# Moving the FFN mid-activation transposes from the tensor engine and PSUM to 32×32 block transposes on the vector engine

A Trainium2 kernel in raw Bass, reviewed for correctness before it was run.

## The reference

~~~python
import jax, jax.numpy as jnp
from jax import lax
import numpy as np
D_MODEL = 2048
BATCH = 1
SEQ = 256
DEPTH = 2
N_MIXERS = 2
HEAD_DIM = 128
MIX_WIDTH = D_MODEL
N_MEM_HEADS = 4
N_MIX_HEADS = (MIX_WIDTH - N_MEM_HEADS * HEAD_DIM) // HEAD_DIM
N_KV_GROUPS = 2
HEADS_PER_GROUP = N_MIX_HEADS // N_KV_GROUPS
N_MEM = 256
Q_BLOCK = 128
CMP_LEN = 32
CMP_STRIDE = 16
CMP_HIDDEN = 2 * HEAD_DIM
SEL_BLOCK = 64
N_SEL = 16
WINDOW = 512
N_BRANCH = 3
D_FF = 5632
CONV_WIDTH = 3
ROPE_THETA = 10000.0
NORM_EPS = 1e-6
SB_COLS = 3 * N_MIX_HEADS * HEAD_DIM + N_MEM_HEADS * HEAD_DIM
NSA_COLS = (N_MIX_HEADS * HEAD_DIM + 6 * N_KV_GROUPS * HEAD_DIM
            + N_BRANCH * N_MIX_HEADS + N_MEM_HEADS * HEAD_DIM)
kernel_name = "hybrid_stickbreak_nsa_memory_convffn"
def rmsnorm(x, g):
    xf = x.astype(jnp.float32)
    y = xf * lax.rsqrt(jnp.mean(xf * xf, axis=-1, keepdims=True) + NORM_EPS)
    return (y * g.astype(jnp.float32)).astype(x.dtype)
def rope_tables(positions):
    inv_freq = jnp.power(ROPE_THETA, -jnp.arange(0, HEAD_DIM, 2, dtype=jnp.float32) / HEAD_DIM)
    ang = positions.astype(jnp.float32)[..., None] * inv_freq
    return jnp.cos(ang)[:, :, None, :], jnp.sin(ang)[:, :, None, :]
def apply_rope(u, cos, sin):
    uf = u.astype(jnp.float32)
    u1, u2 = uf[..., :HEAD_DIM // 2], uf[..., HEAD_DIM // 2:]
    return jnp.concatenate([u1 * cos - u2 * sin, u2 * cos + u1 * sin], axis=-1).astype(u.dtype)
def masked_softmax(s, mask):
    s = jnp.where(mask, s, -jnp.inf)
    m = jnp.max(s, axis=-1, keepdims=True)
    m = jnp.where(jnp.isfinite(m), m, 0.0)
    e = jnp.exp(s - m)
    return e / jnp.maximum(jnp.sum(e, axis=-1, keepdims=True), 1e-30)
def split_cols(a, sizes):
    outs, start = [], 0
    for n in sizes:
        outs.append(a[..., start:start + n])
        start += n
    return outs
def stick_breaking_attention(q, k, v):
    B, S, H, Dh = q.shape
    scale = Dh ** -0.5
    outs = []
    for blk in range(S // Q_BLOCK):
        end = (blk + 1) * Q_BLOCK
        qb = q[:, blk * Q_BLOCK:end]
        kp, vp = k[:, :end], v[:, :end]
        z = jnp.einsum('bthd,bshd->bhts', qb, kp).astype(jnp.float32) * scale
        t_pos = blk * Q_BLOCK + jnp.arange(Q_BLOCK)
        mask = jnp.arange(end)[None, :] < t_pos[:, None]
        log_keep = jnp.where(mask, jax.nn.log_sigmoid(-z), 0.0)
        log_keep_between = lax.cumsum(log_keep, axis=3, reverse=True) - log_keep
        a = jnp.where(mask, jnp.exp(jax.nn.log_sigmoid(z) + log_keep_between), 0.0)
        outs.append(jnp.einsum('bhts,bshd->bthd', a.astype(v.dtype), vp))
    return jnp.concatenate(outs, axis=1)
def stick_breaking_mixer(h, w_in):
    B, S, _ = h.shape
    q, k, v, q_mem = split_cols(h @ w_in, [N_MIX_HEADS * HEAD_DIM] * 3 + [N_MEM_HEADS * HEAD_DIM])
    shp = (B, S, N_MIX_HEADS, HEAD_DIM)
    o = stick_breaking_attention(q.reshape(shp), k.reshape(shp), v.reshape(shp))
    return o.reshape(B, S, N_MIX_HEADS * HEAD_DIM), q_mem
def compress(u, pe, w1, w2):
    B, S, G, Dh = u.shape
    ch = u.reshape(B, S // CMP_STRIDE, CMP_STRIDE, G, Dh)
    blk = jnp.concatenate([ch[:, :-1], ch[:, 1:]], axis=2) + pe[:, None, :]
    nc = blk.shape[1]
    flat = blk.transpose(0, 1, 3, 2, 4).reshape(B, nc, G, CMP_LEN * Dh)
    return jax.nn.silu(flat @ w1) @ w2
def overlap_matrix(nc, ns):
    c0 = jnp.arange(nc)[:, None] * CMP_STRIDE
    s0 = jnp.arange(ns)[None, :] * SEL_BLOCK
    ov = jnp.minimum(c0 + CMP_LEN, s0 + SEL_BLOCK) - jnp.maximum(c0, s0)
    return jnp.maximum(ov, 0).astype(jnp.float32) / CMP_STRIDE
def nsa_mixer(h, w_in, pe, w1, w2, cos, sin):
    B, S, _ = h.shape
    G, HPG, Dh = N_KV_GROUPS, HEADS_PER_GROUP, HEAD_DIM
    kvw = G * Dh
    q, kc, vc, ks, vs, kw, vw, g_logit, q_mem = split_cols(
        h @ w_in, [N_MIX_HEADS * Dh] + [kvw] * 6 + [N_BRANCH * N_MIX_HEADS, N_MEM_HEADS * Dh])
    q = apply_rope(q.reshape(B, S, N_MIX_HEADS, Dh), cos, sin)
    kc = apply_rope(kc.reshape(B, S, G, Dh), cos, sin)
    ks = apply_rope(ks.reshape(B, S, G, Dh), cos, sin)
    kw = apply_rope(kw.reshape(B, S, G, Dh), cos, sin)
    vc, vs, vw = (u.reshape(B, S, G, Dh) for u in (vc, vs, vw))
    gates = jax.nn.sigmoid(g_logit.astype(jnp.float32)).reshape(B, S, N_MIX_HEADS, N_BRANCH)
    scale = Dh ** -0.5
    t = jnp.arange(S)
    qg = q.reshape(B, S, G, HPG, Dh)
    k_cmp = compress(kc, pe[0], w1[0], w2[0])
    v_cmp = compress(vc, pe[1], w1[1], w2[1])
    nc = k_cmp.shape[1]
    s_c = jnp.einsum('btghd,bcgd->bghtc', qg, k_cmp).astype(jnp.float32) * scale
    c_end = jnp.arange(nc) * CMP_STRIDE + CMP_LEN - 1
    p_c = masked_softmax(s_c, c_end[None, :] <= t[:, None])
    o_cmp = jnp.einsum('bghtc,bcgd->btghd', p_c.astype(v_cmp.dtype), v_cmp)
    ns = S // SEL_BLOCK
    imp = jnp.einsum('bghtc,cj->bgtj', p_c, overlap_matrix(nc, ns))
    cur = t // SEL_BLOCK
    jb = jnp.arange(ns)[None, :]
    valid = jb <= cur[:, None]
    forced = (jb == 0) | (jb == cur[:, None]) | (jb == cur[:, None] - 1)
    score = jnp.where(forced, jnp.inf, jnp.where(valid, imp, -jnp.inf))
    n_sel = min(N_SEL, ns)
    _, idx = lax.top_k(score, n_sel)
    sel_ok = idx <= cur[None, None, :, None]
    ks_blocks = ks.reshape(B, ns, SEL_BLOCK, G, Dh).transpose(0, 3, 1, 2, 4)
    vs_blocks = vs.reshape(B, ns, SEL_BLOCK, G, Dh).transpose(0, 3, 1, 2, 4)
    pad = ((0, 0), (WINDOW, 0), (0, 0), (0, 0))
    kw_pad, vw_pad = jnp.pad(kw, pad), jnp.pad(vw, pad)
    gather_blocks = jax.vmap(jax.vmap(lambda kb, ib: kb[ib]))
    nqb = S // Q_BLOCK
    q_blocks = jnp.moveaxis(qg.reshape(B, nqb, Q_BLOCK, G, HPG, Dh), 1, 0)
    idx_blocks = jnp.moveaxis(idx.reshape(B, G, nqb, Q_BLOCK, n_sel), 2, 0)
    ok_blocks = jnp.moveaxis(sel_ok.reshape(B, G, nqb, Q_BLOCK, n_sel), 2, 0)
    def query_block(args):
        qb, idxb, okb, bi = args
        tq = bi * Q_BLOCK + jnp.arange(Q_BLOCK)
        kg = gather_blocks(ks_blocks, idxb)
        vg = gather_blocks(vs_blocks, idxb).reshape(B, G, Q_BLOCK, n_sel * SEL_BLOCK, Dh)
        s_s = jnp.einsum('btghd,bgtnkd->bghtnk', qb, kg).astype(jnp.float32) * scale
        s_s = s_s.reshape(B, G, HPG, Q_BLOCK, n_sel * SEL_BLOCK)
        tok = idxb[..., None] * SEL_BLOCK + jnp.arange(SEL_BLOCK)
        m_s = okb[..., None] & (tok <= tq[None, None, :, None, None])
        p_s = masked_softmax(s_s, m_s.reshape(B, G, 1, Q_BLOCK, n_sel * SEL_BLOCK))
        o_s = jnp.einsum('bghtm,bgtmd->btghd', p_s.astype(vg.dtype), vg)
        kwin = lax.dynamic_slice_in_dim(kw_pad, bi * Q_BLOCK, Q_BLOCK + WINDOW, axis=1)
        vwin = lax.dynamic_slice_in_dim(vw_pad, bi * Q_BLOCK, Q_BLOCK + WINDOW, axis=1)
        kp = bi * Q_BLOCK - WINDOW + jnp.arange(Q_BLOCK + WINDOW)
        m_w = (kp[None, :] <= tq[:, None]) & (kp[None, :] > tq[:, None] - WINDOW) & (kp[None, :] >= 0)
        s_w = jnp.einsum('btghd,bsgd->bghts', qb, kwin).astype(jnp.float32) * scale
        p_w = masked_softmax(s_w, m_w)
        o_w = jnp.einsum('bghts,bsgd->btghd', p_w.astype(vwin.dtype), vwin)
        return o_s, o_w
    o_sel, o_win = lax.map(query_block, (q_blocks, idx_blocks, ok_blocks, jnp.arange(nqb)))
    shp = (B, S, N_MIX_HEADS, Dh)
    o_sel = jnp.moveaxis(o_sel, 0, 1).reshape(shp)
    o_win = jnp.moveaxis(o_win, 0, 1).reshape(shp)
    o = (gates[..., 0:1] * o_cmp.reshape(shp) + gates[..., 1:2] * o_sel
         + gates[..., 2:3] * o_win).astype(h.dtype)
    return o.reshape(B, S, N_MIX_HEADS * Dh), q_mem
def memory_attention(q_mem, mem_n, w_kv):
    B, S, _ = q_mem.shape
    km, vm = split_cols(mem_n @ w_kv, [N_MEM_HEADS * HEAD_DIM] * 2)
    q = q_mem.reshape(B, S, N_MEM_HEADS, HEAD_DIM)
    km = km.reshape(B, -1, N_MEM_HEADS, HEAD_DIM)
    vm = vm.reshape(B, -1, N_MEM_HEADS, HEAD_DIM)
    s = jnp.einsum('bthd,bmhd->bhtm', q, km).astype(jnp.float32) * HEAD_DIM ** -0.5
    p = jax.nn.softmax(s, axis=-1)
    return jnp.einsum('bhtm,bmhd->bthd', p.astype(vm.dtype), vm).reshape(B, S, N_MEM_HEADS * HEAD_DIM)
def conv_ffn(h, w_gate, w_up, conv_w, conv_b, w_down):
    S = h.shape[1]
    g_pre = h @ w_gate
    gp = jnp.pad(g_pre, ((0, 0), (CONV_WIDTH - 1, 0), (0, 0)))
    gc = conv_b
    for k in range(CONV_WIDTH):
        gc = gc + gp[:, k:k + S] * conv_w[k]
    return (jax.nn.silu(gc) * (h @ w_up)) @ w_down
def setup_inputs(seed: int = 0) -> dict:
    key = jax.random.key(seed)
    ks = jax.random.split(key, 16)
    f32 = jnp.float32
    n_sb = len(range(0, DEPTH, N_MIXERS))
    n_nsa = len(range(1, DEPTH, N_MIXERS))
    def normal(k, shape, scale):
        return jax.random.normal(k, shape, f32) * scale
    positions = (jax.random.randint(ks[2], (BATCH, 1), 0, 4096, dtype=jnp.int32)
                 + jnp.arange(SEQ, dtype=jnp.int32)[None, :])
    return {
        "x": normal(ks[0], (BATCH, SEQ, D_MODEL), 1.0),
        "mem": normal(ks[1], (BATCH, N_MEM, D_MODEL), 1.0),
        "positions": positions,
        "norm_g": 1.0 + normal(ks[3], (DEPTH, 5, D_MODEL), 0.05),
        "w_in_sb": normal(ks[4], (n_sb, D_MODEL, SB_COLS), D_MODEL ** -0.5),
        "w_in_nsa": normal(ks[5], (n_nsa, D_MODEL, NSA_COLS), D_MODEL ** -0.5),
        "cmp_pe": normal(ks[6], (n_nsa, 2, CMP_LEN, HEAD_DIM), 0.1),
        "cmp_w1": normal(ks[7], (n_nsa, 2, CMP_LEN * HEAD_DIM, CMP_HIDDEN), (CMP_LEN * HEAD_DIM) ** -0.5),
        "cmp_w2": normal(ks[8], (n_nsa, 2, CMP_HIDDEN, HEAD_DIM), CMP_HIDDEN ** -0.5),
        "w_mem_kv": normal(ks[9], (DEPTH, D_MODEL, 2 * N_MEM_HEADS * HEAD_DIM), D_MODEL ** -0.5),
        "w_o": normal(ks[10], (DEPTH, MIX_WIDTH, D_MODEL), MIX_WIDTH ** -0.5),
        "w_ffn_gate": normal(ks[11], (DEPTH, D_MODEL, D_FF), D_MODEL ** -0.5),
        "w_ffn_up": normal(ks[12], (DEPTH, D_MODEL, D_FF), D_MODEL ** -0.5),
        "ffn_conv_w": normal(ks[13], (DEPTH, CONV_WIDTH, D_FF), CONV_WIDTH ** -0.5),
        "ffn_conv_b": normal(ks[14], (DEPTH, D_FF), 0.01),
        "w_ffn_down": normal(ks[15], (DEPTH, D_FF, D_MODEL), D_FF ** -0.5),
    }
def reference(x, mem, positions, norm_g, w_in_sb, w_in_nsa, cmp_pe, cmp_w1, cmp_w2,
              w_mem_kv, w_o, w_ffn_gate, w_ffn_up, ffn_conv_w, ffn_conv_b, w_ffn_down):
    cos, sin = rope_tables(positions)
    for i in range(DEPTH):
        j = i // N_MIXERS
        h = rmsnorm(x, norm_g[i, 0])
        if i % N_MIXERS == 0:
            o_mix, q_mem = stick_breaking_mixer(h, w_in_sb[j])
        else:
            o_mix, q_mem = nsa_mixer(h, w_in_nsa[j], cmp_pe[j], cmp_w1[j], cmp_w2[j], cos, sin)
        o_mem = memory_attention(q_mem, rmsnorm(mem, norm_g[i, 4]), w_mem_kv[i])
        attn = jnp.concatenate([o_mix, o_mem], axis=-1) @ w_o[i]
        x = x + rmsnorm(attn, norm_g[i, 1])
        h = rmsnorm(x, norm_g[i, 2])
        f = conv_ffn(h, w_ffn_gate[i], w_ffn_up[i], ffn_conv_w[i], ffn_conv_b[i], w_ffn_down[i])
        x = x + rmsnorm(f, norm_g[i, 3])
    return x
_drawn_inputs = setup_inputs
def setup_inputs(seed=0):
    import zlib
    import numpy as np
    out = dict(_drawn_inputs(seed))
    spreads = {}
    factors = {'ffn_conv_b': 7.036}
    for name, (base, spread) in spreads.items():
        noise = np.random.default_rng([zlib.crc32(name.encode()), seed]).standard_normal(out[name].shape)
        drawn = base * np.exp(spread * noise) if base else spread * noise
        out[name] = __import__('jax').numpy.asarray(drawn.astype(out[name].dtype))
    for name, factor in factors.items():
        out[name] = (out[name] * factor).astype(out[name].dtype)
    return out
~~~

## The kernel before

This version passed the check below.

Parts that the change does not touch are left out, as marked.

~~~python
import itertools
from contextlib import ExitStack
import numpy as np
import concourse.bass as bass
from concourse import mybir
F32 = mybir.dt.float32
F32R = mybir.dt.float32r
BF16 = mybir.dt.bfloat16
I32 = mybir.dt.int32
ACT = mybir.ActivationFunctionType
ALU = mybir.AluOpType
AX_X = mybir.AxisListType.X
P = 128
T = 256
D = 2048
DT = D // P
DFF = 5632
FT = DFF // P
W = 512
HEADS, MEM_HEADS, GROUPS = 12, 4, 2
HPG = HEADS // GROUPS
CMP_STRIDE, CMP_LEN = 16, 32
NC = T // CMP_STRIDE - 1
SCALE = P ** -0.5
EPS = 1e-6
NEG = -1e30
GUARD = -1e29
RING = 4
LEAD = 3
PAIRS = DFF // W
MAGIC = 1.5 * 2.0 ** 23
TWO_PI_PARTS = (6.28125, 1.93500518798828125e-3, 3.01991598e-7)
C_IDENT, C_NEGL, C_NEGONES, C_FREQ = 0, P, 2 * P, 3 * P
C_SEL = 3 * P + P // 2
C_ONES, C_EPS, C_HALFPI = (C_SEL + 2 * NC + k for k in (0, 2, 3))
C_PERM = C_SEL + 2 * NC + 4
C_COLS = C_PERM + 2 * P
M_IDENT, M_STICK, M_CAUSAL, M_CMP = 0, P, 2 * P, 3 * P
M_COLS = 3 * P + 2 * CMP_STRIDE
# ... lines 40 to 67 left out
def schedule():
# ... lines 69 to 122 left out
    at, do = s.at, s.do
    def stage(name, turn, dest, banks=(6, 7), rope=0, scale="h"):
        k = len(s.staged)
        s.staged.append((name, banks, dest, rope, scale))
# ... lines 127 to 172 left out
    for j in range(8):
        do(8 + j, "turnx", 0, j, on="pe act dve")
    for c in range(4):
        do(at("qm0", c), "xsq", 0, c, on="act")
# ... lines 177 to 184 left out
    for g in range(MEM_HEADS):
        t = at("q0", 3) + 4 * g
        do(t, "memA", g, on="pe act dve")
        do(t + 2, "memB", g, on="pe act")
        do(t + 3, "memC", g, on="pe dve")
    heads = [at("v0", 6) + 6 * h for h in range(8)] + [at("v2", 6) + 3 * h for h in range(4)]
    for h, t in enumerate(heads):
        do(t, "stickA", h, on="pe act dve")
        do(t + 2, "stickB", h, on="pe act")
        do(t + 3, "stickC", h, on="pe dve")
    at_once = [0, 0, 1, 2, 3, 4, 5, 6]
    post(0, [f"o0{c}" for c in range(4)], at_once)
    def ffn_steps(l):
        def evacuate(name, tick):
            k = len(s.staged)
            s.staged.append((name, None, "ffn", 0, "p"))
            do(tick, "evac", k, on="act")
        for i in range(PAIRS):
            n = PAIRS * l + i
            g = at(f"g{l}.{i}") + (3 if i == 0 else 0)
            for part in range(2):
                do(g + part, "taps", n, part, on="sp")
            evacuate(f"g{l}.{i}", g)
            do(g + 8, "shift", n, on="sp")
            for part in range(6):
                do(g + 3 + part, "conv", n, part, on="dve")
            do(g + 9, "silu", n, on="act")
            evacuate(f"u{l}.{i}", g + 10)
            do(g + 11, "gateup", n, on="dve")
            do(g + 12, "turnmid", n, on="pe")
            do(g + 13, "midhi", n, on="act")
            do(g + 14, "midlo", n, on="dve")
        post(2 * l + 1, [f"d{l}{c}" for c in range(4)], range(5, 13) if l == 0 else None)
    ffn_steps(0)
    for q in range(4):
        do(at("d02", 2 * q), "load_mem", 1, q, on="sp")
    for j in range(8):
        do(at("d03", 9 + j), "feed_mem", 1, j, on="act dve")
    do(at("mem1k", 5), "small1", on="sp")
    stage("mem1k", at("mem1v", 5), "km", scale="m")
    keep("mem1v", "vm", scale="m")
    do(at("mem1k", 6), "angles", on="pool")
    do(at("mem1v", 4), "angles", on="act")
    stage("kcvc", at("kskw", 3), "kcvc", rope=2)
    do(at("gates"), "gates", on="act")
    do(at("kskw", 1), "gatesT", on="pe act dve")
    do(at("kskw", 4), "windows", 0, on="act dve")
    do(at("kskw", 6), "windows", 1, on="act dve")
    stage("kskw", at("vsvw", 3), "kskw", rope=4)
    keep("vsvw", "vsvw")
    stage("qm1", at("qa", 2), "qm")
    for k in range(2):
        do(at(f"cmp{k}"), "hidden", k, on="act")
        do(at(f"cmp{k}") + 1, "hidT", k, on="pe act dve")
        do(at(f"cmp{k}") + 2, "cmp", k, on="pe dve")
    stage("qa", at("qb", 3), "q0", rope=4)
    stage("qb", at("qc", 3), "q1", rope=4)
    stage("qc", at("qc") + 4, "q2", rope=4)
    base = at("qa", 4)
    for g in range(MEM_HEADS):
        t = [at("qa", 4), at("qa", 6), at("qb", 0), at("qb", 2)][g]
        do(t, "memA", 4 + g, on="pe act dve")
        do(t + 2, "memB", 4 + g, on="pe act")
        do(t + 3, "memC", 4 + g, on="pe dve")
    base = at("qb", 4)
    for h in range(HEADS):
        t = base + 2 * h
        do(t, "nsaA", h, on="pe dve act")
        do(t + 1, "nsaS", h, on="dve")
        do(t + 2, "nsaB", h, on="pe act dve")
        do(t + 3, "nsaC", h, on="pe dve")
    post(2, [f"o1{c}" for c in range(4)], at_once)
    ffn_steps(1)
    rank = {"nsaB": 0, "memB": 1, "nsaC": 2, "memC": 3, "stickC": 4, "stickB": 5, "nsaA": 10, "nsaS": 10,
            "memA": 10, "stickA": 10, "rope": 11}
    for e in ("pe", "act", "dve"):
# ... lines 261 to 263 left out
PLAN = schedule()
def build(nc, A):
    with ExitStack() as ctx:
        def sb(name, shape, dt=F32, stack=ctx):
            return stack.enter_context(nc.sbuf_tensor(name, shape, dt))
        def sem(name):
            return ctx.enter_context(nc.semaphore(name))
# ... lines 271 to 332 left out
        B = [ctx.enter_context(nc.psum_tensor(f"bank{b}", [P, W], F32)) for b in range(8)]
# ... lines 334 to 374 left out
        SMALL = 16 * 2
        L1_LOADS = 16 * 3
        TICKS = len(PLAN.pieces)
        APART = {t: name for name in ("o03", "o13", "d13") for t in PLAN.chunks[name].ticks[-RING:]}
        NORMS = [0, 2, 3, 5, 7]
        FEED_GAIN = [(0, 0), (0, 2), (1, 0), (1, 2)]
        ROPED = [k for k, v in enumerate(PLAN.staged) if v[3]]
        PARTS = {k: sum(v[3] for v in PLAN.staged[:k + 1]) for k in ROPED}
        COPIED = [k for k, v in enumerate(PLAN.staged) if v[2] != "ffn"]
        FFN = [k for k, v in enumerate(PLAN.staged) if v[2] == "ffn"]
# ... lines 385 to 406 left out
        def _(sp_):
# ... lines 408 to 418 left out
            def load_mem(l, q):
                if l:
                    sp_.wait_ge(mf_done, 2 * PAIRS)
                    sp_.wait_ge(piece_done, PLAN.at(f"u0.{PAIRS - 1}") + 1)
                if (l, q) == (0, 0):
# ... lines 424 to 432 left out
            def small1():
                sp_.wait_ge(piece_done, PLAN.at("d03") + 1)
                sp_.dma_start(pos[:], A["positions"]).then_inc(s_l1, 16)
                sp_.dma_start(w2[:], A["cmp_w2"]).then_inc(s_l1, 16)
                sp_.dma_start(pe[:], A["cmp_pe"]).then_inc(s_l1, 16)
            def taps_row(n, part):
                l, i = divmod(n, PAIRS)
# ... lines 440 to 462 left out
        def _(pe_):
            mm, tr = nc.tensor.matmul, nc.tensor.transpose
            bank_read = {}
            def take(b, by, value):
                if b in bank_read:
                    pe_.wait_ge(*bank_read[b])
# ... lines 469 to 482 left out
            def wide(c, p, n):
# ... lines 484 to 493 left out
                elif c.gate and c.gate[0] == "mid":
                    pe_.wait_ge(mid_done, FT // 2 * c.gate[1] + p + 1)
                elif c.gate and kt0 < HEADS:
                    pe_.wait_ge(ho_done, HEADS * c.gate[1] + kt0 + 2)
# ... lines 498 to 552 left out
            def compress(c, p, n):
# ... lines 554 to 562 left out
                m.then_inc(piece_done, 1)
            def msum():
                take(4, mroot_done, 1)
                pe_.wait_ge(s_small, SMALL)
                pe_.wait_ge(msq_done, 3)
# ... lines 568 to 571 left out
                m.then_inc(msum_done, 1)
            def turnx(f, j):
                if (f, j) == (0, 0):
                    pe_.wait_ge(s_small, SMALL)
# ... lines 576 to 579 left out
                for b in sorted({fed_from(f, j, q)[0] for q in range(2)}):
                    take(b, h_done, 8 * f + j + 1)
                for q in range(2):
                    b, at = fed_from(f, j, q)
                    for t in range(2):
                        kt = 2 * j + q
                        m = tr(B[b][:, at + t * P:at + (t + 1) * P], x[:, t, kt * P:(kt + 1) * P], ident)
                m.then_inc(xturned, 1)
            def turn(k):
                name, banks, dest, rope, _ = PLAN.staged[k]
                if rope:
                    pe_.wait_ge(roped, PARTS[k])
                else:
                    pe_.wait_ge(staged, 2 * k + 2)
                for i, b in enumerate(banks):
                    take(b, copied, 2 * COPIED.index(k) + i + 1)
                    for q in range(2):
                        for t in range(2):
                            at = (2 * i + q) * P
                            m = tr(B[b][:, q * T + t * P:q * T + (t + 1) * P], st[:, k % 2, t, at:at + P], ident)
                    m.then_inc(turned, 1)
            def turnmid(n):
                pe_.wait_ge(mf_done, 2 * n + 2)
                for b in range(2):
                    take(4 + b, mid_done, 2 * n + b + 1)
                    for q in range(2):
                        out = B[4 + b][:, q * T:(q + 1) * T].rearrange("p (m j) -> p j m", j=2)
                        for j in range(2):
                            at = (2 * b + q) * P
                            m = tr(out[:, j, :], mf[:, j, at:at + P], ident)
                    m.then_inc(mturned, 1)
            def rxturn(f):
                take(5, rxp_done, f + 1)
                pe_.wait_ge(rx_done, f + 1)
                for j in range(2):
                    m = add(B[5][:, 2 * j:2 * j + 2], cst[:, C_PERM + j * P:C_PERM + (j + 1) * P], rx[:, :], j == 0)
                m.then_inc(rxp_ready, 1)
            def copied_at(name):
                return 2 * COPIED.index(where_staged[name]) + 2
            def memA(g):
                l, k = divmod(g, MEM_HEADS)
                take(4, me_ready, 2 * g + 2)
                pe_.wait_ge(copied, copied_at(f"qm{l}"))
                for t in range(2):
                    m = add(B[4][:, t * T:(t + 1) * T], qm[:, k, half(t)], km[:, k, :], t == 0)
                m.then_inc(ms_ready, 1)
            def memB(g):
                take(6, mpt_ready, g + 1)
                pe_.wait_ge(mp_ready, g + 1)
                for m_ in range(2):
                    for t in range(2):
                        m = tr(B[6][:, m_ * T + t * P:m_ * T + (t + 1) * P], pm[:, t, half(m_)], ident)
                m.then_inc(mt_ready, 1)
            def memC(g):
                l, k = divmod(g, MEM_HEADS)
                take(5, mo_done, g + 1)
                pe_.wait_ge(mpt_ready, g + 1)
                if k == 0:
# ... lines 638 to 640 left out
            def stickA(hd):
                s, k = hd // 4 % 2, hd % 4
                S = B[4]
                take(4, a_ready, hd + 1)
                pe_.wait_ge(copied, copied_at(f"k{hd // 4}"))
                add(S[:, 0:T], k4[:, s, k, 0:P], q4[:, s, k, :], True, False)
# ... lines 647 to 649 left out
            def stickB(hd):
                S = B[4]
# ... lines 652 to 657 left out
                m.then_inc(c_ready, 1)
            def stickC(hd):
                s, at = hd // 4 % 2, slice(hd % 4 * P, (hd % 4 + 1) * P)
                take(5, ho_done, hd + 1)
# ... lines 662 to 664 left out
                add(B[5][:, P:T], v4[:, s, 1, at], aw[:, T:T + P], False).then_inc(pv_ready, 1)
            def gatesT():
                take(5, gexp_done, 2)
                pe_.wait_ge(gt_done, 1)
# ... lines 669 to 693 left out
            def nsaA(hd):
# ... lines 695 to 698 left out
                S0, S1 = B[4], B[5]
                take(4, ne0_ready, hd + 1)
                add(S0[:, 0:T], q[0], kT[:, g, :, 0:P], True, False)
                for t in range(2):
# ... lines 703 to 705 left out
                add(S0[:, T:T + 32], identb, msk[:, M_CMP:M_CMP + 32], False).then_inc(ns_ready, 1)
                take(5, ne1_ready, hd + 1)
                add(S1[:, :], q[1], kT[:, g, :, :].rearrange("p b t -> p (b t)"), True, False)
                add(S1[:, P:T], identb, causal_mask, False, False)
                add(S1[:, T + P:2 * T], identb, causal_mask, False).then_inc(ns_ready, 1)
            def nsaB(hd):
                pe_.wait_ge(np_ready, hd + 1)
                for b, by in ((0, npt_act), (1, npt_dve)):
                    X = B[6 + b]
                    take(6 + b, by, hd + 1)
                    tr(X[:, 0:P], ps0[:, b, :], ident)
                    tr(X[:, P:2 * P], ps1[:, b, 0:P], ident)
                    tr(X[:, 2 * P:3 * P], ps1[:, b, P:T], ident)
                    tr(X[0:NC, 3 * P:4 * P], psc[:, b, 0:NC], ident).then_inc(nt_ready, 1)
            def nsaC(hd):
                g = hd // HPG
                O = B[4]
                take(4, ho_done, HEADS + hd + 1)
                pe_.wait_ge(npt_act, hd + 1)
                pe_.wait_ge(npt_dve, hd + 1)
                if hd == 0:
                    pe_.wait_ge(cmp_done, 2)
                    pe_.wait_ge(kept, 2 * where_kept["vsvw"] + 2)
                for b, pt in enumerate((pts, ptw)):
                    at = slice((2 * b + g) * P, (2 * b + g + 1) * P)
                    add(O[:, 0:T], v1[:, 0, at], pt[:, 0:T], b == 0, False)
                    add(O[:, P:T], v1[:, 1, at], pt[:, T:T + P], False, False)
                for b, pt in enumerate((pts, ptw)):
                    m = add(O[:, half(b)], vcmp[0:NC, g, :], pt[0:NC, 3 * P:4 * P], False, b == 1)
                m.then_inc(pv_ready, 1)
            kinds = {"wide": wide, "gates": gates, "cmp": compress}
            does = {"msum": msum, "turnx": turnx, "turn": turn, "turnmid": turnmid, "rxturn": rxturn, "memA": memA, "memB": memB, "memC": memC,
                    "stickA": stickA, "stickB": stickB, "stickC": stickC, "gatesT": gatesT, "hidT": hidT, "cmp": cmp,
                    "nsaA": nsaA, "nsaB": nsaB, "nsaC": nsaC}
            for n, (c, p) in enumerate(PLAN.pieces):
                if n:
                    pe_.wait_ge(lo_done, n + 1)
                if n in APART:
                    apart(c, p, n)
                elif c.gate in (("h", 1), ("h", 3)) and p == 0:
                    first_feed(c, n)
                else:
                    kinds[c.kind](c, p, n)
                for step, args in steps("pe", n):
                    does[step](*args)
        @block.scalar
        def _(act_):
            act = nc.scalar.activation
            done = [0]
            def finish(ins):
                ins.then_inc(act_step, 1)
                done[0] += 1
                act_.wait_ge(act_step, done[0])
            act_.dma_start(gains[:], A["gains"]).then_inc(s_gains, 16)
            act_.wait_ge(warm_set, 1)
            act(guard[:, 7:8], guard[:, 6:7], ACT.Copy)
            def first_pieces():
                act_.wait_ge(s_first, 16)
                act(hi[0][:, 0:W], raw[0][:, 0:W], ACT.Copy).then_inc(first_whi, 1)
                act_.wait_ge(s_gains, 16)
                act_.wait_ge(s_first_mem, 16)
                act(amem[:, 0, 0, :], memT[:, 0, :], ACT.Copy, scale=gains[:, 0, 2, 0:1]).then_inc(first_mhi, 1)
                act_.wait_ge(landed[0], 16)
                act(hi[0][:, W:2 * W], raw[0][:, W:2 * W], ACT.Copy).then_inc(hi_done, 1)
                act(amem[:, 1, 0, :], memT[:, 1, :], ACT.Copy, scale=gains[:, 0, 2, 1:2]).then_inc(mhi_done, 1)
            def round_piece(n):
                c, _ = PLAN.pieces[n]
# ... lines 773 to 776 left out
                if n >= RING:
                    act_.wait_ge(piece_done, n - RING + 1)
                act(hi[k][:, 0:w], raw[k][:, 0:w], ACT.Copy).then_inc(hi_done, 1)
            def feed_mem(l, j):
                if (l, j) == (0, 0):
# ... lines 782 to 791 left out
            def mem_square(q):
# ... lines 793 to 795 left out
                act(msq[:, min(q, 1), :], quarters[0][q].rearrange("p k t -> p (k t)"), ACT.Square).then_inc(msq_act, 1)
            def msum():
                act_.wait_ge(s_small, SMALL)
                act(neg[:], cst[:, C_NEGL:C_NEGL + 2 * P], ACT.Copy).then_inc(neg_done, 1)
                act_.wait_ge(msum_done, 1)
                act(root[:], B[4][:, 0:4].rearrange("p (t o) -> p t o", o=2)[:, :, 0], ACT.Sqrt, bias=col(C_EPS),
                    scale=1.0 / D).then_inc(mroot_done, 1)
            def turnx(f, j):
                l, g = FEED_GAIN[f]
                if f == 2:
# ... lines 806 to 858 left out
            def ychunk(k, i):
# ... lines 860 to 863 left out
                act_.wait_ge(piece_done, c.last + 1)
                act(mf[:, 0, :], B[c.banks[0]][:, :], ACT.Square, accum_out=ss[:, 0, i:i + 1]).then_inc(y_sq, 1)
                act_.wait_ge(y_gain, 2 * n + 1)
                act(mf[:, 1, :], B[c.banks[1]][:, :], ACT.Square, accum_out=ss[:, 1, i:i + 1]).then_inc(y_sq, 1)
            def last_square(k, t):
                c = PLAN.chunks[("o03", None, "o13", "d13")[k]]
# ... lines 870 to 873 left out
                else:
                    act_.wait_ge(tile0_done, (1, None, 2, 3)[k])
                act(mf[:, t, :], B[c.banks[t]][:, :], ACT.Square, accum_out=ss[:, t, 3:4]).then_inc(y_sq, 1)
                act_.wait_ge(tot_done, n)
                act(root[:, t:t + 1], tot[:, t:t + 1], ACT.Sqrt, bias=col(C_EPS), scale=1.0 / D).then_inc(root_y, 1)
            def tile(k, t):
                last_square(k, t)
            def last_tile(t):
                last_square(3, t)
                act_.wait_ge(rpost_done, NORMS[3] + t + 1)
                for c in (1, 2, 3):
                    act_.wait_ge(y_gain, 31 + t if c == 3 else 30)
                    act(y[:, c, t, :], y[:, c, t, :], ACT.Copy, scale=rpost[:, t:t + 1]).then_inc(y_scaled, 1)
            def warm(k):
                act(guard[:, 7:8], col(C_EPS), ACT.Sqrt)
# ... lines 889 to 891 left out
            def xscale(k, c):
                act_.wait_ge(rpost_done, NORMS[k + 1])
                act_.wait_ge(y_gain, 8 * k + 2 * c + 2)
                for t in range(2):
                    act(y[:, c, t, :], y[:, c, t, :], ACT.Copy, scale=rpost[:, t:t + 1]).then_inc(y_scaled, 1)
            def memA(g):
                act_.wait_ge(mb_ready, g + 1)
                for t in range(2):
                    act(pm[:, t, :], B[4][:, t * T:(t + 1) * T], ACT.Exp, bias=nb[:, t:t + 1], scale=SCALE,
                        accum_out=sums[:, t:t + 1]).then_inc(me_ready, 1)
            def memB(g):
                act_.wait_ge(mt_ready, g + 1)
                act(ptm[:].rearrange("p a t -> p (a t)"), B[6][:, :], ACT.Copy).then_inc(mpt_ready, 1)
            def stickA(hd):
                act_.wait_ge(z_ready, hd + 1)
                act(ab[:], B[4][:, 0:384], ACT.Abs, scale=SCALE).then_inc(abs_ready, 1)
                act_.wait_ge(abs_ready, hd + 1)
                finish(act(ab[:], ab[:], ACT.Exp, scale=-1.0))
                act(ab[:], ab[:], ACT.Ln, bias=1.0).then_inc(ln_ready, 1)
            def stickB(hd):
                act_.wait_ge(c_ready, hd + 1)
                act(aw[:], B[4][:, 0:384], ACT.Exp, scale=SCALE).then_inc(a_ready, 1)
            def silu(n):
                act_.wait_ge(conv_done, n + 1)
                for t in range(2):
                    act(cv[:, t, :], cv[:, t, :], ACT.Silu).then_inc(silu_done, 1)
            def midhi(n):
                l, i = divmod(n, PAIRS)
                for b in range(2):
                    act_.wait_ge(mturned, 2 * n + b + 1)
                    kt = 4 * i + 2 * b
                    act(mid[:, kt:kt + 2, 0, :], B[4 + b][:, :].rearrange("p (q t) -> p q t", q=2), ACT.Copy)\
                        .then_inc(midhi_done, 1)
            def angles():
                act_.wait_ge(ang_done, 1)
                act(sinf[:, :, P // 2:P], red[:].rearrange("p (t f) -> p t f", t=2), ACT.Sin).then_inc(sin_done, 1)
                finish(act(tmp[:], red[:], ACT.Abs))
                for k in range(2):
                    act(cosf[:, :, k * P // 2:(k + 1) * P // 2], tmp[:].rearrange("p (t f) -> p t f", t=2), ACT.Sin,
                        scale=-1.0, bias=col(C_HALFPI)).then_inc(cos_done, 1)
            def gates():
                act_.wait_ge(piece_done, PLAN.at("gates") + 1)
                act(gt[0:3 * HEADS, :], B[4][0:3 * HEADS, 0:T], ACT.Copy).then_inc(gt_done, 1)
            def gatesT():
                act_.wait_ge(gtT_done, 1)
                act_.wait_ge(g_done, 1)
                for t in range(2):
                    act(eg[:, t, :], B[5][:, t * 3 * HEADS:(t + 1) * 3 * HEADS], ACT.Exp, scale=nrx[:, t:t + 1])\
                        .then_inc(gexp_done, 1)
            def windows(k):
                act_.wait_ge(win_done, k + 1)
                act(blk[k][:, :, 0:2 * NC], blkf[k][:], ACT.Copy).then_inc(blkhi_done, 1)
            def hidden(k):
                act_.wait_ge(piece_done, PLAN.at(f"cmp{k}") + 1)
                act(hidp[0:4 * NC, :], B[5 - k][0:4 * NC, 0:T], ACT.Copy).then_inc(hid_evac, 1)
            def hidT(k):
                act_.wait_ge(hidT_done, k + 1)
# ... lines 949 to 962 left out
            def nsaB(hd):
                act_.wait_ge(nt_ready, 2 * hd + 1)
                act(pts[:], B[6][:, :], ACT.Copy).then_inc(npt_act, 1)
            does = {"feed_mem": feed_mem, "msum": msum, "turnx": turnx, "mem_square": mem_square, "xsq": xsq, "xscale": xscale, "rx": rx_root, "evac": evac,
                    "keep": keep, "ychunk": ychunk, "warm": warm, "tile": tile, "last_tile": last_tile, "post": post, "memA": memA, "memB": memB,
# ... lines 968 to 979 left out
        def _(dve):
# ... lines 981 to 983 left out
            def finish(ins):
                ins.then_inc(dve_step, 1)
                count[0] += 1
                dve.wait_ge(dve_step, count[0])
            nc.vector.memset(guard[:], 0.0).then_inc(warm_set, 1)
            def memory_rest(kt):
                return stt(amem[:, kt, 1, :], memT[:, kt, :], gains[:, 0, 2, kt:kt + 1], amem[:, kt, 0, :].bitcast(F32),
# ... lines 991 to 1017 left out
            def mem_square(q):
                if q:
                    dve.wait_ge(msq_act, q + 1)
                    tt(msq[:, 0, :], msq[:, 0, :], msq[:, 1, :], ALU.add).then_inc(msq_done, 1)
            def msum():
                dve.wait_ge(mroot_done, 1)
                nc.vector.reciprocal(rmem[:], root[:]).then_inc(rmem_done, 1)
            def turnx(f, j):
                l, g = FEED_GAIN[f]
                for q in range(2):
# ... lines 1028 to 1038 left out
            def rx_inverse(f):
                dve.wait_ge(x_sq, 8 * (f + 1))
                nc.vector.reduce_sum(xtot[:], xs[:], AX_X).then_inc(xtot_done, 1)
                dve.wait_ge(root_x, f + 1)
                nc.vector.reciprocal(rx[:], root[:]).then_inc(rx_done, 1)
                if f == 2:
                    dve.wait_ge(rx_done, f + 1)
# ... lines 1046 to 1055 left out
            def rope(k, part):
                H = PLAN.staged[k][3]
# ... lines 1058 to 1080 left out
            def post(k):
                dve.wait_ge(y_sq, 8 * (k + 1))
                nc.vector.reduce_sum(tot[:], ss[:], AX_X).then_inc(tot_done, 1)
                dve.wait_ge(root_y, NORMS[k + 1])
                nc.vector.reciprocal(rpost[:], root[:]).then_inc(rpost_done, 1)
            def last_norm(k, t):
                n = NORMS[k] + t + 1
                dve.wait_ge(y_sq, 8 * k + 7 + t)
                nc.vector.reduce_sum(tot[:, t:t + 1], ss[:, t, :], AX_X).then_inc(tot_done, 1)
                dve.wait_ge(root_y, n)
                nc.vector.reciprocal(rpost[:, t:t + 1], root[:, t:t + 1]).then_inc(rpost_done, 1)
                dve.wait_ge(rpost_done, n)
            def last_gain(k, t):
# ... lines 1094 to 1115 left out
            def xadd(k, c):
# ... lines 1117 to 1124 left out
                for t in range(2):
                    dve.wait_ge(y_scaled, 6 * k + 2 * (c - 1) + t + 1)
                    at = x[:, t, c * W:(c + 1) * W]
                    tt(at, at, y[:, c, t, :], ALU.add).then_inc(x_new, 1)
            def memA(g):
                dve.wait_ge(ms_ready, g + 1)
                finish(nc.vector.reduce_max(mxs[:, 0:2], B[4][:].rearrange("p (t m) -> p t m", t=2), AX_X))
# ... lines 1132 to 1137 left out
            def split_out(k, src, by):
                finish(ts(o[:, k, 0, :], src, 1.0, None, ALU.mult))
                tt(o[:, k, 1, :], src, o[:, k, 0, :].bitcast(F32), ALU.subtract).then_inc(by, 1)
            def memC(g):
                dve.wait_ge(mv_ready, g + 1)
                split_out(HEADS + g % MEM_HEADS, B[5][:, 0:T], mo_done)
            def stickA(hd):
# ... lines 1145 to 1149 left out
                tt(spl[:], rl[:], sph[:].bitcast(F32), ALU.subtract).then_inc(sp_ready, 1)
            def stickC(hd):
                dve.wait_ge(pv_ready, hd + 1)
                split_out(hd, B[5][:, 0:T], ho_done)
            def conv(n, part):
                k = FFN[2 * n]
                g, later = st[:, k % 2], st[:, (k + 1) % 2]
# ... lines 1157 to 1160 left out
                if part == 0:
                    dve.wait_ge(staged, 2 * k + 2)
                    dve.wait_ge(s_taps, 32 * (n + 1))
                    tt(cv[:], g, row[2], ALU.mult).then_inc(conv_step, 1)
                elif part == 1:
                    after(1)
                    tt(cv[:], cv[:], row[3], ALU.add).then_inc(conv_step, 1)
                elif part == 2:
                    tt(mf[:, 1, :], g[:, 0, :], taps[:, 1, :], ALU.mult).then_inc(conv_step, 1)
                    after(3)
                    tt(cv[:, 1, :], cv[:, 1, :], mf[:, 1, :], ALU.add).then_inc(conv_step, 1)
                elif part == 3:
                    dve.wait_ge(s_shift, 48 * (n + 1))
                    tt(mf[:, 0, :], later[:, 1, :], taps[:, 1, :], ALU.mult).then_inc(conv_step, 1)
                    after(5)
                    tt(cv[:, 0, :], cv[:, 0, :], mf[:, 0, :], ALU.add).then_inc(conv_step, 1)
                elif part == 4:
                    tt(later, later, row[0], ALU.mult).then_inc(conv_step, 1)
                else:
                    after(7)
                    tt(cv[:], cv[:], later, ALU.add).then_inc(conv_done, 1)
            def gateup(n):
                k = FFN[2 * n + 1]
                for t in range(2):
                    dve.wait_ge(silu_done, 2 * n + t + 1)
                    dve.wait_ge(staged, 2 * k + t + 1)
                    tt(mf[:, t, :], st[:, k % 2, t, :], cv[:, t, :], ALU.mult).then_inc(mf_done, 1)
            def midlo(n):
                l, i = divmod(n, PAIRS)
                for b in range(2):
                    dve.wait_ge(midhi_done, 2 * n + b + 1)
                    kt = 4 * i + 2 * b
                    tt(mid[:, kt:kt + 2, 1, :], B[4 + b][:, :].rearrange("p (q t) -> p q t", q=2),
                       mid[:, kt:kt + 2, 0, :].bitcast(F32), ALU.subtract).then_inc(mid_done, 1)
            def rxturn(f):
                dve.wait_ge(rxp_ready, f // 2 + 1)
                for t in range(2):
                    at = slice(t * P // 2, (t + 1) * P // 2)
                    copy(rxp[at, :], B[5][at, 0:4].rearrange("p (j t) -> p j t", t=2)[:, :, t]).then_inc(rxp_done, 1)
            def gatesT():
                dve.wait_ge(gexp_done, 2)
                finish(ts(eg[:], eg[:], 1.0, None, ALU.add))
                parts = eg[:].rearrange("p t (h b) -> p t h b", b=3)
                nc.vector.reciprocal(G[:, :, 0:2].rearrange("p h t -> p t h"), parts[:, :, :, 0])
                for t in range(2):
                    m = nc.vector.reciprocal(G[:, :, 2 + 2 * t:4 + 2 * t], parts[:, t, :, 1:3])
                finish(m)
            def windows(k):
                u, bf = (kc, vc)[k], blkf[k]
                if k == 0:
                    dve.wait_ge(copied, 2 * COPIED.index(ROPED[0]) + 2)
                for g in range(GROUPS):
                    v = u[:, g, :].rearrange("p (c b) -> p b c", b=CMP_STRIDE)
                    for a in range(2):
                        js = slice(a * CMP_STRIDE, (a + 1) * CMP_STRIDE)
                        m = tt(bf[:, js, g * NC:(g + 1) * NC], v[:, :, a:a + NC],
                               pe[:, k, js].rearrange("p (j o) -> p j o", o=1).broadcast_to((P, CMP_STRIDE, NC)), ALU.add)
                m.then_inc(win_done, 1)
                dve.wait_ge(blkhi_done, k + 1)
                tt(blk[k][:, :, 2 * NC:4 * NC], blkf[k][:], blk[k][:, :, 0:2 * NC].bitcast(F32), ALU.subtract)\
                    .then_inc(blk_done, 1)
            def hidT(k):
                dve.wait_ge(hexp_done, k + 1)
                finish(ts(ehid[:, 1, :], ehid[:, 0, :], 1.0, None, ALU.add))
                finish(nc.vector.reciprocal(ehid[:, 2, :], ehid[:, 1, :]))
                tt(hs[:, k, :, :].rearrange("p a b -> p (a b)"), B[5 - k][:, 0:4 * NC], ehid[:, 2, :], ALU.mult)\
                    .then_inc(hs_done, 1)
# ... lines 1228 to 1233 left out
            def nsaA(hd):
                dve.wait_ge(ns_ready, 2 * hd + 1)
                rm, S0, S1 = nc.vector.reduce_max, B[4], B[5]
                rm(mxs[:, 0:2], S0[:, T:T + 32].rearrange("p (t c) -> p t c", t=2)[:, :, 0:NC], AX_X)
                finish(rm(mxs[:, 2:4], S0[:, 0:T].rearrange("p (b t) -> p b t", b=2), AX_X))
                ts(nb[:, 0:4], mxs[:, 0:4], GUARD, -SCALE, ALU.max, ALU.mult).then_inc(nb0_ready, 1)
                dve.wait_ge(ns_ready, 2 * hd + 2)
                finish(rm(mxs[:, 4:6], S1[:, :].rearrange("p (b t) -> p b t", b=2), AX_X))
                ts(nb[:, 4:6], mxs[:, 4:6], GUARD, -SCALE, ALU.max, ALU.mult).then_inc(nb1_ready, 1)
            def nsaS(hd):
                dve.wait_ge(ne0_ready, hd + 1)
                dve.wait_ge(ne1_ready, hd + 1)
                finish(ts(guard[:, 0:6], sums[:, 0:6], 1e-30, None, ALU.max))
                finish(nc.vector.reciprocal(rs[:, 0:6], guard[:, 0:6]))
                finish(tt(wgt[:, 0:6], rs[:, 0:6], G[:, hd, :], ALU.mult))
                parts = [psc[:, 0, 0:NC], psc[:, 1, 0:NC], ps0[:, 0, :], ps0[:, 1, :], ps1[:, 0, :], ps1[:, 1, :]]
                for k, part in enumerate(parts):
                    m = ts(part, part, wgt[:, k:k + 1], None, ALU.mult)
                m.then_inc(np_ready, 1)
            def nsaB(hd):
                dve.wait_ge(nt_ready, 2 * hd + 2)
                copy(ptw[:], B[7][:, :]).then_inc(npt_dve, 1)
            def nsaC(hd):
                dve.wait_ge(pv_ready, HEADS + hd + 1)
                split_out(hd, B[4][:, 0:T], ho_done)
            does = {"feed_mem": feed_mem, "msum": msum, "turnx": turnx, "rx": rx_inverse, "turned": turned_copy,
                    "rope": rope, "ychunk": ychunk, "post": post, "xadd": xadd, "tile": tile, "last_tile": last_tile, "mem_square": mem_square, "memA": memA, "memC": memC, "stickA": stickA,
                    "stickC": stickC, "conv": conv, "rxturn": rxturn, "gateup": gateup, "midlo": midlo, "gatesT": gatesT,
                    "windows": windows, "hidT": hidT, "cmp": cmp, "nsaA": nsaA, "nsaS": nsaS, "nsaB": nsaB, "nsaC": nsaC}
            for n in range(-LEAD, TICKS):
                if n + LEAD < TICKS:
                    split_piece(n + LEAD)
                for step, args in steps("dve", n):
                    does[step](*args)
        @block.gpsimd
        def _(pool):
            tt, ts = nc.gpsimd.tensor_tensor, nc.gpsimd.tensor_scalar
            count = [0]
            def finish(ins):
                ins.then_inc(pool_step, 1)
                count[0] += 1
                pool.wait_ge(pool_step, count[0])
            pool.dma_start(cst[:], A["consts"]).then_inc(s_small, 16)
            pool.dma_start(msk[:], A["masks"]).then_inc(s_small, 16)
            def angles():
                pool.wait_ge(s_l1, L1_LOADS)
                finish(nc.gpsimd.tensor_copy(posf[:], pos[:]))
                m = P // 2
                for t in range(2):
# ... lines 1283 to 1292 left out
                pool.wait_ge(trig_done, 1)
            does = {"angles": angles}
            for n in range(TICKS):
                for step, args in steps("pool", n):
                    does[step](*args)
def kernel(x, mem, positions, norm_g, w_in_sb, w_in_nsa, cmp_pe, cmp_w1, cmp_w2, w_mem_kv, w_o,
           w_ffn_gate, w_ffn_up, ffn_conv_w, ffn_conv_b, w_ffn_down):
# ... lines 1300 to 1362 left out
    A = {n: nc.dram_tensor("in_" + n, a.shape, mybir.dt.from_np(a.dtype), kind="ExternalInput").ap()
         for n, a in arrays.items()}
    A["out"] = nc.dram_tensor("out", (P, 2, D), F32, kind="ExternalOutput").ap()
# ... lines 1366 to 1369 left out
~~~

## The change

The gated FFN product in `mf` must be transposed before it can feed the down projection. Instead of eight PE transposes per pair into banks 4 and 5, the vector engine now transposes 32×32 blocks straight from `mf` into `cv`, which is free once `gateup` has read it. The sixteen block transposes are spread over four ticks, and `midhi` and `midlo` then split `cv` into its high and low parts. This takes transposes off the PE, and the split no longer reads PSUM.

~~~diff
--- before.py
+++ after.py
@@ -210,11 +210,12 @@
                 do(g + 3 + part, "conv", n, part, on="dve")
             do(g + 9, "silu", n, on="act")
             evacuate(f"u{l}.{i}", g + 10)
             do(g + 11, "gateup", n, on="dve")
-            do(g + 12, "turnmid", n, on="pe")
-            do(g + 13, "midhi", n, on="act")
-            do(g + 14, "midlo", n, on="dve")
+            for r in range(4):
+                do(g + 11 + r, "turnmid", n, r, on="dve")
+            do(g + 15, "midhi", n, on="act")
+            do(g + 15, "midlo", n, on="dve")
         post(2 * l + 1, [f"d{l}{c}" for c in range(4)], range(5, 13) if l == 0 else None)
     ffn_steps(0)
     for q in range(4):
         do(at("d02", 2 * q), "load_mem", 1, q, on="sp")
@@ -597,18 +598,8 @@
                         for t in range(2):
                             at = (2 * i + q) * P
                             m = tr(B[b][:, q * T + t * P:q * T + (t + 1) * P], st[:, k % 2, t, at:at + P], ident)
                     m.then_inc(turned, 1)
-            def turnmid(n):
-                pe_.wait_ge(mf_done, 2 * n + 2)
-                for b in range(2):
-                    take(4 + b, mid_done, 2 * n + b + 1)
-                    for q in range(2):
-                        out = B[4 + b][:, q * T:(q + 1) * T].rearrange("p (m j) -> p j m", j=2)
-                        for j in range(2):
-                            at = (2 * b + q) * P
-                            m = tr(out[:, j, :], mf[:, j, at:at + P], ident)
-                    m.then_inc(mturned, 1)
             def rxturn(f):
                 take(5, rxp_done, f + 1)
                 pe_.wait_ge(rx_done, f + 1)
                 for j in range(2):
@@ -733,9 +724,9 @@
                 for b, pt in enumerate((pts, ptw)):
                     m = add(O[:, half(b)], vcmp[0:NC, g, :], pt[0:NC, 3 * P:4 * P], False, b == 1)
                 m.then_inc(pv_ready, 1)
             kinds = {"wide": wide, "gates": gates, "cmp": compress}
-            does = {"msum": msum, "turnx": turnx, "turn": turn, "turnmid": turnmid, "rxturn": rxturn, "memA": memA, "memB": memB, "memC": memC,
+            does = {"msum": msum, "turnx": turnx, "turn": turn, "rxturn": rxturn, "memA": memA, "memB": memB, "memC": memC,
                     "stickA": stickA, "stickB": stickB, "stickC": stickC, "gatesT": gatesT, "hidT": hidT, "cmp": cmp,
                     "nsaA": nsaA, "nsaB": nsaB, "nsaC": nsaC}
             for n, (c, p) in enumerate(PLAN.pieces):
                 if n:
@@ -916,12 +907,12 @@
                 for t in range(2):
                     act(cv[:, t, :], cv[:, t, :], ACT.Silu).then_inc(silu_done, 1)
             def midhi(n):
                 l, i = divmod(n, PAIRS)
+                act_.wait_ge(mturned, n + 1)
                 for b in range(2):
-                    act_.wait_ge(mturned, 2 * n + b + 1)
                     kt = 4 * i + 2 * b
-                    act(mid[:, kt:kt + 2, 0, :], B[4 + b][:, :].rearrange("p (q t) -> p q t", q=2), ACT.Copy)\
+                    act(mid[:, kt:kt + 2, 0, :], cv[:, b, :].rearrange("p (q t) -> p q t", q=2), ACT.Copy)\
                         .then_inc(midhi_done, 1)
             def angles():
                 act_.wait_ge(ang_done, 1)
                 act(sinf[:, :, P // 2:P], red[:].rearrange("p (t f) -> p t f", t=2), ACT.Sin).then_inc(sin_done, 1)
@@ -1184,14 +1175,23 @@
                 for t in range(2):
                     dve.wait_ge(silu_done, 2 * n + t + 1)
                     dve.wait_ge(staged, 2 * k + t + 1)
                     tt(mf[:, t, :], st[:, k % 2, t, :], cv[:, t, :], ALU.mult).then_inc(mf_done, 1)
+            def turnmid(n, r):
+                dve.wait_ge(mf_done, 2 * n + 2)
+                made = mf[:].rearrange("p j (f b i) -> p j f b i", b=4, i=32)
+                turned_ = cv[:].rearrange("p a w -> p (a w)").rearrange("p (f m j) -> p j f m", f=4, j=2)
+                for a in range(4):
+                    m = nc.vector.transpose(turned_[32 * r:32 * r + 32, :, :, 32 * a:32 * a + 32],
+                                            made[32 * a:32 * a + 32, :, :, r, :])
+                if r == 3:
+                    m.then_inc(mturned, 1)
             def midlo(n):
                 l, i = divmod(n, PAIRS)
                 for b in range(2):
                     dve.wait_ge(midhi_done, 2 * n + b + 1)
                     kt = 4 * i + 2 * b
-                    tt(mid[:, kt:kt + 2, 1, :], B[4 + b][:, :].rearrange("p (q t) -> p q t", q=2),
+                    tt(mid[:, kt:kt + 2, 1, :], cv[:, b, :].rearrange("p (q t) -> p q t", q=2),
                        mid[:, kt:kt + 2, 0, :].bitcast(F32), ALU.subtract).then_inc(mid_done, 1)
             def rxturn(f):
                 dve.wait_ge(rxp_ready, f // 2 + 1)
                 for t in range(2):
@@ -1257,9 +1257,9 @@
                 dve.wait_ge(pv_ready, HEADS + hd + 1)
                 split_out(hd, B[4][:, 0:T], ho_done)
             does = {"feed_mem": feed_mem, "msum": msum, "turnx": turnx, "rx": rx_inverse, "turned": turned_copy,
                     "rope": rope, "ychunk": ychunk, "post": post, "xadd": xadd, "tile": tile, "last_tile": last_tile, "mem_square": mem_square, "memA": memA, "memC": memC, "stickA": stickA,
-                    "stickC": stickC, "conv": conv, "rxturn": rxturn, "gateup": gateup, "midlo": midlo, "gatesT": gatesT,
+                    "stickC": stickC, "conv": conv, "rxturn": rxturn, "turnmid": turnmid, "gateup": gateup, "midlo": midlo, "gatesT": gatesT,
                     "windows": windows, "hidT": hidT, "cmp": cmp, "nsaA": nsaA, "nsaS": nsaS, "nsaB": nsaB, "nsaC": nsaC}
             for n in range(-LEAD, TICKS):
                 if n + LEAD < TICKS:
                     split_piece(n + LEAD)
~~~

## The check

The check is the build for the chip, then a run in the instruction-level simulator with its race detector on. The run must end, and the outputs must be finite and agree with the reference within bounds. The ways it can end:

A. it passes
B. a data race: two accesses to the same memory (SBUF, PSUM or DRAM) that nothing orders, a PSUM bank conflict among them
C. a semaphore race: a wait that different increments can meet, or an increment or clear that is not ordered with a wait and can change what the wait sees
D. deadlock or hang: instructions wait on each other for ever, whether the build finds the cycle, the simulator stops, or the run times out
E. NaN or inf turns up in an output or on the way
F. wrong values: finite, but they differ from the reference by more than the check allows
G. a read of memory that was never written or still holds another tile's data, or an access out of bounds
H. the build refuses the kernel: no space, an operand or instruction that the hardware rules do not allow, or a check of the builder such as low-precision accumulation
I. the chip stops the program with an error

## The review, before the run

**Layout.** The old code put `mf[m, j, f*128 + p]` at partition p, time `2m+j`, with `f = 2b+q`.
- In the new code `made` splits a column as `f*128 + 32r + i`, and `turned_` places an element at `f*256 + 2m + j`.
- One call moves partitions `32a..` to partitions `32r..`. Both views are [32, 2, 4, 32], which is eight 32×32 blocks with the block dimension innermost.
- Block transposition gives `cv[32r+i, f*256 + 2(32a+p) + j] = mf[32a+p, j, f*128+32r+i]`, the old mapping.
- `cv[:, b, :]` with `q=2` starts at `b*512 + q*256`, which is feature block `2b+q`.
- Over four `r` and four `a`, all 128 partitions and all 1024 columns are written.

**Operand rules.** Both sides have three free dimensions, start at partitions that are multiples of 32, and hold 256 elements. The Trainium skill's VectorE page describes this engine's transpose as independent 32×32 blocks. There is one SBUF input, so the two-input quadrant hazard does not apply. What remains open is whether the builder accepts a multi-dimensional strided view.

**`cv` before the transpose.** ACT's Silu is ordered by `silu_done` in `gateup`. `gateup` reads `cv`, and `dve.wait_ge(mf_done, 2 * n + 2)` closes both that read and the read-after-write on `mf`. At tick g+11 `gateup` is registered before `turnmid` r=0, and neither name is in the visible part of `rank`.

**`cv` after the transpose.** Only the last of the sixteen transposes carries `mturned`. In-order completion covers the others, as `windows` and `gatesT` already assume. `midhi` waits `n + 1`, matching one increment per pair over 22 pairs. `midlo` waits on `midhi_done`, so its read of DVE-written data is also ordered.

**Reuse of `cv` in the next pair.** `conv(n+1, 0)` overwrites `cv`. With eight ticks per chunk the normal period is 16, so that is tick g+19 against `midlo` at g+15. For i=0 the extra 3 shrinks the distance to 13, so `conv(1, 0)` is at g+16, still after g+15. ACT's read is closed by `midhi_done`. `midlo`'s own read against the conv write is a same-engine read-then-write, ordered only by the DVE queue. That is sound for an in-order engine. It is the place deserving the least trust.

**`mf`.** The next writer is `conv(n+1, 2)`, after `midlo`, which transitively waited on all transposes. `ychunk` on ACT follows `midhi`, which waited on `mturned`.

**`mid` reuse in layer 1.** ACT used to learn through PE's `mturned` that layer 0's down projection had finished reading. `mturned` now comes from DVE. The evacuation of the layer 1 gate chunk must still wait for its PE pieces, and `round_piece` waits on `piece_done`, so ACT remains behind the d0 matmuls. `mid_done` still rises by two per pair, 22 per layer, matching `FT // 2`.

**Layer 1 memory load.** `load_mem(1, …)` waits on `mf_done` 22, which no longer means `cv` is idle, and the destination is not shown. It is issued in d02, about 38 ticks after `midlo(10)`. Reuse of the raw ring should put SP behind later `lo_done` increments, so an alias with `cv` would still be ordered.

**Banks 4 and 5.** Removing `take(4 + b, mid_done, …)` leaves the previous reader in `bank_read`, which is now the true last reader. No collision is added.

**Deadlock.** At g+15 DVE waits for ACT's `midhi`, which waits for DVE's g+14. `round_piece(g+18)` needs piece g+14, whose split is issued at DVE tick g+11. The first d00 piece needing pair 10 is p=20, at tick g+29. No cycle is found.

**Numerics.** The transpose moves fp32 bits. The split `cv - hi` is the same arithmetic as before.

Chances: A 74%, B 9%, C 1%, D 3%, E 1%, F 5%, G 1%, H 5%, I 1%.

Forecast: A.

## The result

The version failed with a data race.

~~~text
RaceCondition: Single-core race (core 0)
WRITE(cv) without proper synchronization with prior op READ(cv) which is DVE instruction #383, but this WRITE is only synchronized with DVE instructions through #380.
Prior Instruction I-17536 : DVE TensorTensor wait:S[midhi_done]>=2 out=[dt.float32r@mid_5_set+1280:[[22528, 128], [512, 2], [1, 256]]] in=[dt.float32@cv_set+512:[[1024, 128], [1, 512]], dt.float32@mid_5_set+1024:[[22528, 128], [512, 2], [1, 256]]] op=AluOpType.subtract  update:S[mid_done]++1
Current Instruction I-17541 : DVE TensorTensor wait:S[s_taps]>=64 out=[dt.float32@cv_set:[[1024, 128], [1, 1024]]] in=[dt.float32@st_set:[[2048, 128], [1, 1024]], dt.float32@taps_6_set+1024:[[2048, 128], [0, 2], [1, 512]]] op=AluOpType.mult  update:S[conv_step]++1
~~~

## The repair

A later version passed the same check. Against the failing version:

~~~diff
--- before.py
+++ after.py
@@ -1145,18 +1145,20 @@
             def conv(n, part):
                 k = FFN[2 * n]
                 g, later = st[:, k % 2], st[:, (k + 1) % 2]
                 row = [taps[:, r, :].rearrange("p (o f) -> p o f", o=1).broadcast_to((P, 2, W)) for r in range(4)]
                 steps_before = 7 * n
                 def after(m):
                     dve.wait_ge(conv_step, steps_before + m)
                 if part == 0:
                     dve.wait_ge(staged, 2 * k + 2)
+                    if n:
+                        dve.wait_ge(mid_done, 2 * n)
                     dve.wait_ge(s_taps, 32 * (n + 1))
                     tt(cv[:], g, row[2], ALU.mult).then_inc(conv_step, 1)
                 elif part == 1:
                     after(1)
                     tt(cv[:], cv[:], row[3], ALU.add).then_inc(conv_step, 1)
                 elif part == 2:
                     tt(mf[:, 1, :], g[:, 0, :], taps[:, 1, :], ALU.mult).then_inc(conv_step, 1)
                     after(3)
                     tt(cv[:, 1, :], cv[:, 1, :], mf[:, 1, :], ALU.add).then_inc(conv_step, 1)
~~~

## Why

**Which instructions raced.** Both are on DVE.
- The prior read has `wait:S[midhi_done]>=2` and reads `cv_set+512`. In `midlo` the wait is `2 * n + b + 1` and the source is `cv[:, b, :]`, so this is n=0, b=1.
- The write has `wait:S[s_taps]>=64`, covers all 1024 columns of `cv` and increments `conv_step`. In `conv` the wait is `32 * (n + 1)`, so this is `conv(1, 0)`: `tt(cv[:], g, row[2], ALU.mult)`.

**Cause.** Before the change, `midlo` read `B[4 + b]` and never touched `cv`. DVE's last read of `cv` was in `gateup`. Its completion came back to DVE by a chain of semaphores: `mf_done` to PE's `turnmid`, `mturned` to ACT's `midhi`, and `midhi_done` to DVE's own wait in `midlo`. The next pair's overwrite was therefore already ordered.

The change makes `tt(mid[:, kt:kt + 2, 1, :], cv[:, b, :]...` in `midlo` the last DVE reader of `cv`. That instruction signals only `mid_done`. In the failing version's printed code, only PE waits on `mid_done`, for the down projection. `conv(n+1, 0)` waits on `staged` and `s_taps`; for the reported pair the tool message shows that neither these nor earlier waits in the queue carry the end of `midlo(0)` b=1. Only the position in the DVE queue orders the two, and the detector does not count that as synchronization.

**The numbers.** `midlo`'s wait on `midhi_done`, through `act_.wait_ge(mturned, n + 1)`, proves to DVE that its last transpose has finished. In DVE order that transpose (r=3, tick g+14) is followed by the split of tick g+15, then `midlo` b=0 and b=1. If the split is one instruction, the last transpose is #380 and `midlo` b=1 is #383. This matches "only synchronized with DVE instructions through #380". The body of `split_piece` is left out, so the count fits but is not proved.

The schedule puts `conv(1, 0)` at g+16, one tick after `midlo(0)`. More distance alone need not help. By the ring, `conv` at g+19 follows the split of piece g+22. That split follows piece g+18, whose own split is issued at tick g+15 just ahead of `midlo`. Later pairs within a layer probably race too (not run; parts of this chain are left out).

**Repair.** `conv` part 0 gains `if n: dve.wait_ge(mid_done, 2 * n)`. `mid_done` rises twice per pair, so 2n is reached only when `midlo(n-1)` b=1 has completed. Pair 0 has no earlier `midlo`, which the guard reflects. Part 0 is the first write to `cv` in each pair, and part 1 waits on `conv_step`, so one wait is enough. The awaited instructions stand earlier in the same queue and need nothing from `conv(n)`, so no cycle arises.

This orders the accesses by a completion semaphore. It does not merely quiet the check. The repair has no unrelated lines. The block-transpose layout, the copies to `mid` and the schedule are unchanged, and the later version passed with them.

**Not settled.** No run shows whether the failing version's values were right, or whether other pairs would be reported.

## On a chip

Probably only the checker objects: the Trainium skill's TensorE page calls the DVE queue strict FIFO, and by the printed patterns the write starts at column 0 while the read starts at column 512, so the write would have to overtake the read by 512 elements. The VectorE page's measurements of unsafe same-engine pairs are read-after-write, so nothing shown settles this write-after-read.

## The review in hindsight

The review found the exact pair of accesses and the exact trip, with `conv(1, 0)` at g+16 after `midlo` at g+15. It then closed the doubt with this step: "`midlo`'s own read against the conv write is a same-engine read-then-write, ordered only by the DVE queue. That is sound for an in-order engine." It called this the place of least trust, gave B 9% and chose A.

What was assumed without checking is that the race detector accepts queue order on one engine. The question was the check with its detector on, not only the engine's behaviour. The kernel itself suggests otherwise: DVE waits on its own semaphores in many places, through `finish`, `after(m)` and `dve.wait_ge(mf_done, 2 * n + 2)`. The review itself credited that last wait with closing `gateup`'s read of `cv`.

Tracing how DVE learns that each reader of `cv` is done would have shown the gap. The old last reader, `gateup`, came back through `mf_done`, `mturned` and `midhi_done`. The new last reader signals only `mid_done`, and the failing version's printed DVE code has no wait on `mid_done`.

The layout, `mturned` count and reuse arguments for `mf` and the banks were not contradicted by either run.

## What to carry to other kernels

When a change moves a step's source from one buffer to another, list the last reader of the new buffer and find the wait by which the next writer learns that this reader has finished. Do this even when both run on the same engine: here the race detector did not accept DVE queue order alone between a read and a later write. A chain of semaphores through other engines may have covered the old last reader and stop short of the new one.
